# A change to a kernel

A Trainium2 kernel in Tile for eight cores. Each change is traced through the code before it is run; then its result is given, and at the end why.

## The inputs

From the reference program:

~~~python
D_MODEL = 1024
BATCH = 1
SEQ = 2048
DEPTH = 1
DEC_BATCH = 1
DEC_SEQ = 512
PAST_LEN = 128
MIX_WIDTH = D_MODEL
RET_WIDTH = MIX_WIDTH // 2
RET_HEADS = 4
RET_DK = RET_WIDTH // RET_HEADS
RET_DV = RET_WIDTH // RET_HEADS
RET_CHUNK = 128
MLA_HEADS = 8
MLA_D_NOPE = 64
MLA_D_ROPE = 32
MLA_D_V = (MIX_WIDTH - RET_WIDTH) // MLA_HEADS
MLA_Q_LORA = D_MODEL // 4
MLA_KV_LORA = D_MODEL // 8
MLA_BLOCK_Q = 128
N_EXPERTS = 16
EXPERT_FF = D_MODEL
EC_CAPACITY_FACTOR = 2
ROPE_BASE = 10000.0
LN_EPS = 1e-5
RMS_EPS = 1e-6
DN_ALPHA = (2.0 * DEPTH) ** 0.25
DN_BETA = (8.0 * DEPTH) ** -0.25
IN_COLS = 4 * RET_WIDTH + MLA_Q_LORA + MLA_KV_LORA + MLA_D_ROPE
kernel_name = "hymba_retnet_mla_ec_moe_encoder"
_drawn_inputs = setup_float32
def setup_float32(seed: int = 0) -> dict:
    key = jax.random.key(0)
    ks = jax.random.split(key, 24)
    f32 = jnp.float32
    nrm = lambda k, shape, scale: jax.random.normal(k, shape, f32) * scale
    decay_base = jnp.asarray(np.log(2.0 ** (5 + np.arange(RET_HEADS)) - 1.0), f32)
    return {
        "x_prompt": nrm(ks[0], (BATCH, SEQ, D_MODEL), 1.0),
        "x_sample": nrm(ks[1], (DEC_BATCH, DEC_SEQ, D_MODEL), 1.0),
        "w_in": nrm(ks[2], (DEPTH, D_MODEL, IN_COLS), D_MODEL ** -0.5),
        "ret_decay_fwd": decay_base[None] + nrm(ks[3], (DEPTH, RET_HEADS), 0.1),
        "ret_decay_bwd": decay_base[None] + nrm(ks[4], (DEPTH, RET_HEADS), 0.1),
        "ret_gn_w": 1.0 + nrm(ks[5], (DEPTH, RET_WIDTH), 0.01),
        "mla_q_norm_w": 1.0 + nrm(ks[6], (DEPTH, MLA_Q_LORA), 0.01),
        "mla_w_uq": nrm(ks[7], (DEPTH, MLA_Q_LORA, MLA_HEADS * (MLA_D_NOPE + MLA_D_ROPE)), MLA_Q_LORA ** -0.5),
        "mla_kv_norm_w": 1.0 + nrm(ks[8], (DEPTH, MLA_KV_LORA), 0.01),
        "mla_w_ukv": nrm(ks[9], (DEPTH, MLA_KV_LORA, MLA_HEADS * (MLA_D_NOPE + MLA_D_V)), MLA_KV_LORA ** -0.5),
        "mla_out_norm_w": 1.0 + nrm(ks[10], (DEPTH, MLA_HEADS * MLA_D_V), 0.01),
        "w_out": nrm(ks[11], (DEPTH, MIX_WIDTH, D_MODEL), MIX_WIDTH ** -0.5 * DN_BETA),
        "ln1_w": 1.0 + nrm(ks[12], (DEPTH, D_MODEL), 0.01),
        "ln1_b": nrm(ks[13], (DEPTH, D_MODEL), 0.01),
        "w_router": nrm(ks[14], (DEPTH, D_MODEL, N_EXPERTS), D_MODEL ** -0.5),
        "w_gate": nrm(ks[15], (DEPTH, N_EXPERTS, D_MODEL, EXPERT_FF), D_MODEL ** -0.5),
        "w_up": nrm(ks[16], (DEPTH, N_EXPERTS, D_MODEL, EXPERT_FF), D_MODEL ** -0.5),
        "w_down": nrm(ks[17], (DEPTH, N_EXPERTS, EXPERT_FF, D_MODEL), EXPERT_FF ** -0.5 * DN_BETA),
        "ln2_w": 1.0 + nrm(ks[18], (DEPTH, D_MODEL), 0.01),
        "ln2_b": nrm(ks[19], (DEPTH, D_MODEL), 0.01),
    }
def setup_float32(seed=0):
    import zlib
    import numpy as np
    out = dict(_drawn_inputs(seed))
    spreads = {}
    factors = {'ret_gn_w': 8.0,
     'mla_q_norm_w': 8.0,
     'mla_kv_norm_w': 7.296,
     'mla_out_norm_w': 8.0,
     'ln1_w': 4.835,
     'ln1_b': 5.082,
     'ln2_w': 5.783,
     'ln2_b': 5.681}
    for name, (base, spread) in spreads.items():
        noise = np.random.default_rng([zlib.crc32(name.encode()), seed]).standard_normal(out[name].shape)
        drawn = base * np.exp(spread * noise) if base else spread * noise
        out[name] = __import__('jax').numpy.asarray(drawn.astype(out[name].dtype))
    for name, factor in factors.items():
        out[name] = (out[name] * factor).astype(out[name].dtype)
    return out
def setup_inputs():
    return {k: jnp.asarray(v).astype(jnp.bfloat16) for k, v in setup_float32(0).items()}
~~~

## The kernel

This version passes the check below. Parts that the changes do not touch are left out, as marked.

~~~python
import math
import numpy as np
import concourse.bass as bass
from concourse import mybir
F32 = mybir.dt.float32
F16 = mybir.dt.float16
BF16 = mybir.dt.bfloat16
U32 = mybir.dt.uint32
ACTF = mybir.ActivationFunctionType
ALU = mybir.AluOpType
AX = mybir.AxisListType
GROUPS = [list(range(8))]
ALPHA = float(2.0 ** 0.25)
LN_EPS = 1e-5
RMS_EPS = 1e-6
ALL = ("core_a", "core_b", "hbm")
TN = (128, 128, 64)
TO = (0, 128, 256)
ROUNDS = 5
NC_ = 32
def input_shard_spec():
    return {
        "x_prompt": (None, ALL, None),
        "x_sample": (None, ALL, None),
        "w_gate": (None, ALL, None, None),
        "w_up": (None, ALL, None, None),
        "w_down": (None, ALL, None, None),
    }
def _tables():
    pos = np.zeros((8, 128, 3), np.float32)
    for r in range(8):
        for t in range(2):
            pos[r, :, t] = 256 * r + 128 * t + np.arange(128)
        pos[r, :64, 2] = 64 * r + np.arange(64)
    inv = (1.0 / (np.float32(10000.0) ** (np.arange(0, 128, 2, dtype=np.float32) / np.float32(128)))).astype(np.float32)
    ang = (pos[..., None] * inv).astype(np.float32).astype(np.float64)
    ropeN = np.stack([np.cos(ang), np.sin(ang)], axis=3).astype(np.float32)
    inv2 = (1.0 / (np.float32(10000.0) ** (np.arange(0, 32, 2, dtype=np.float32) / np.float32(32)))).astype(np.float32)
    ang2 = (pos[..., None] * inv2).astype(np.float32).astype(np.float64)
    sc = 96.0 ** -0.25
    c2, s2 = np.cos(ang2) * sc, np.sin(ang2) * sc
    ropeK = np.stack([np.concatenate([c2, c2], -1), np.concatenate([-s2, s2], -1)], axis=3).astype(np.float32)
    p320 = np.concatenate([pos[:, :, 0], pos[:, :, 1], pos[:, :64, 2]], axis=1)
    ang3 = (p320[:, None, :] * inv2[None, :, None]).astype(np.float32).astype(np.float64)
    cq, sq = np.cos(ang3) * sc, np.sin(ang3) * sc
    ropeQ = np.stack([np.tile(cq, (1, 8, 1)), np.tile(sq, (1, 8, 1))], axis=2).astype(np.float32)
    core = np.concatenate([ropeN.reshape(8, 128, -1), ropeK.reshape(8, 128, -1), ropeQ.reshape(8, 128, -1)], axis=2)
    j, R, i = np.meshgrid(np.arange(64), np.arange(8), np.arange(64), indexing="ij")
    ds = np.stack([(64 * r + i) - (64 * R + j) for r in range(8)]).astype(np.float32).reshape(8, 64, 512)
    dsp = np.zeros((8, 128, 512), np.float32)
# ... lines 51 to 58 left out
    cep = np.broadcast_to(ce.reshape(8, 1, 32), (8, 128, 32))
    core = np.concatenate([core, dsp, cep], axis=2).astype(np.float32)
    k, t, q = np.meshgrid(np.arange(128), np.arange(2), np.arange(256), indexing="ij")
    dp = (q - (128 * t + k)).astype(np.float32).reshape(128, 512)
    qi = np.broadcast_to(np.concatenate([np.arange(256) + 1.0, 256.0 - np.arange(256)])[None], (128, 512))
    kk = np.stack([255.0 - (np.arange(128)[:, None] + 128 * np.arange(2)), np.arange(128)[:, None] + 128.0 * np.arange(2)], axis=1)
    vals = np.zeros((128, 8, 3, 2), np.float32)
    for R_ in range(8):
        for t_ in range(3):
            vals[:, R_, t_, 0] = R_
            vals[:, R_, t_, 1] = 128 * t_ + np.arange(128)
    valp = vals[:, :, 0:2].reshape(128, 32)
    vals_ = vals[:, :, 2].reshape(128, 16)
    com = np.concatenate([dp, qi, kk.reshape(128, 4), valp, vals_], axis=1).astype(np.float32)
    h = np.zeros((128, 128 * 3 + 256), np.float16)
    h[:, 0:128] = np.eye(128)
    h[:, 128:256] = np.triu(np.ones((128, 128)), 1)
    h[:, 256:384] = 1.0
    h[:, 384:640] = np.arange(256)[None]
    return core, com, h
def kernel(tc, ins, outs):
    nc = tc.nc
    V, S, P, T = nc.vector, nc.scalar, nc.gpsimd, nc.tensor
    core_np, com_np, h_np = _tables()
    NCORE, NCOM = core_np.shape[2], com_np.shape[1]
    core_d = nc.inline_tensor(core_np.reshape(8 * 128, NCORE), name="tabcore")
    com_d = nc.inline_tensor(com_np, name="tabcom")
    h_d = nc.inline_tensor(h_np, name="tabh")
    pid = nc.sync.partition_id()
    x1_mine = nc.dram_tensor("x1_mine", [320 * 1024], F16)
    x1_all = nc.dram_tensor("x1_all", [2560 * 1024], F16)
    y_mine = nc.dram_tensor("y_mine", [2560 * 1024], BF16)
    fin_mine = nc.dram_tensor("fin_mine", [320 * 1024], BF16)
    fin_all = nc.dram_tensor("fin_all", [2560 * 1024], BF16)
    def bcast(out, in_, kind, pattern):
        with tc.collective(replica_groups=GROUPS, shared_outs=[out], sems=1) as cc:
            (recv,) = cc.sems
            inc = cc.remote_dma_broadcast_einops(out, in_, remote_sem=recv, **{kind: pattern})
            cc.wait_inc(recv, inc, acquire=[out])
    gp = tc.alloc_tile_pool(name="glob", bufs=1)
    psum = tc.alloc_tile_pool(name="psum", bufs=2, space=bass.MemoryType.PSUM)
    def pA():
        return psum.tile([128, 2, 512], F32, name="pA", tag="A", bufs=2)
    def pB(dt=F32):
        return psum.tile([128, 512 if dt == F32 else 1024], dt, name="pB", tag="B", bufs=2)
    def pO():
        return psum.tile([128, 512], F32, name="pO", tag="O", bufs=1)
    def pM(dt=F32):
        return psum.tile([128, 512 if dt == F32 else 1024], dt, name="pM", tag="M", bufs=1)
    com = gp.tile([128, NCOM], F32, name="com")
    hh = gp.tile([128, 640], F16, name="hh")
    ident, utri, ones, iota = hh[:, 0:128], hh[:, 128:256], hh[:, 256:384], hh[:, 384:640]
    X = gp.tile([128, 3, 1024], BF16, name="X")
    lnw = gp.tile([128, 4, 1024], BF16, name="lnw")
    x1 = gp.tile([128, 3, 1024], F16, name="x1")
    wr = gp.tile([128, 8, 16], BF16, name="wr")
    identb = gp.tile([128, 128], BF16, name="identb")
    identf = gp.tile([128, 128], F32, name="identf")
    mp = tc.alloc_tile_pool(name="mix", bufs=1)
    pp = tc.alloc_tile_pool(name="proj", bufs=1, side="right")
    core = pp.tile([128, NCORE], F32, name="core")
# ... lines 120 to 128 left out
    kk = com[:, 1024:1028]
    def rrow(ap):
        return ap.partition_broadcast(128)
    nc.sync.dma_start(out=hh[:], in_=h_d[:, :])
# ... lines 133 to 135 left out
    win = pp.tile([128, 8, 2464], BF16, name="win")
# ... lines 137 to 139 left out
    wuq = pp.tile([128, 2, 768], BF16, name="wuq")
    nc.sync.dma_start(out=wuq[:], in_=ins["mla_w_uq"][0].rearrange("(k p) c -> p k c", p=128))
    wukv = pp.tile([128, 8, 128], BF16, name="wukv")
    nc.sync.dma_start(out=wukv[:], in_=ins["mla_w_ukv"][0].rearrange("p (h c) -> p h c", h=8))
    ncol = mp.tile([128, 8], BF16, name="ncol")
# ... lines 145 to 147 left out
    ncf = mp.tile([128, 8], F32, name="ncf")
    V.tensor_copy(ncf[:, 0:7], ncol[:, 0:7])
    dec = mp.tile([128, 8], BF16, name="dec")
# ... lines 151 to 155 left out
    gnw = mp.tile([128, 512], BF16, name="gnw")
# ... lines 157 to 162 left out
    half = gp.tile([128, 8], F32, name="half")
    V.memset(half[:], -0.5)
    epsc = gp.tile([128, 2], F32, name="epsc")
    def rsqrt(out, in_, eps, tmp):
        n = in_.shape[0]
        P.tensor_scalar(tmp, in_, float(eps), None, op0=ALU.add)
        hv = half[0:n, 0:1]
        P.tensor_tensor(out, tmp, hv.to_broadcast(list(in_.shape)) if list(in_.shape) != [n, 1] else hv, op=ALU.pow)
    xT = pp.tile([128, 8, 320], BF16, name="xT")
    for t in range(3):
        tn = TN[t]
# ... lines 174 to 177 left out
        V.tensor_copy(xT[:, :, TO[t]:TO[t] + tn], tpv[:, :, 0:tn])
    def proj(out, t, c0, c1):
        tn = TN[t]
        for k in range(8):
            T.matmul(out, lhsT=xT[:, k, TO[t]:TO[t] + tn], rhs=win[:, k, c0:c1], start=(k == 0), stop=(k == 7))
    sqk = pp.tile([128, 8, 640], F16, name="sqk")
    sv = pp.tile([128, 8, 3, 65], F16, name="sv")
# ... lines 185 to 188 left out
    lat = pp.tile([128, 3, 384], F32, name="lat")
    krt = pp.tile([128, 3, 32], F32, name="krt")
    ms = pp.tile([128, 3, 2], F32, name="ms")
    mst = pp.tile([128, 3, 2], F32, name="mst")
    rs = pp.tile([128, 3, 2], F32, name="rs")
    junk = pp.tile([128, 512], F32, name="junk")
    V.memset(krt[:], 0.0)
    for t in range(3):
        tn = TN[t]
        pm = pA()[:, 0, :]
# ... lines 199 to 205 left out
    kra = pp.tile([128, 3, 32], F32, name="kra")
    krb = pp.tile([128, 3, 2, 16], F32, name="krb")
# ... lines 208 to 212 left out
    cqT = pp.tile([128, 2, 320], F16, name="cqT")
    ckT = pp.tile([128, 320], F16, name="ckT")
    for t in range(3):
        tn, to = TN[t], TO[t]
# ... lines 217 to 225 left out
    wrot = pp.tile([128, 2, 8, 96 - 32], BF16, name="wrot")
    wnop = pp.tile([128, 2, 512], BF16, name="wnop")
# ... lines 228 to 230 left out
    wrr = pp.tile([128, 2, 2, 256], BF16, name="wrr")
# ... lines 232 to 235 left out
    wkn = pp.tile([128, 2, 512], BF16, name="wkn")
# ... lines 237 to 247 left out
    for g in range(2):
# ... lines 249 to 252 left out
        t1 = pp.tile([128, 320], F32, name="t1", bufs=2)
        t2 = pp.tile([128, 320], F32, name="t2", bufs=2)
# ... lines 255 to 259 left out
        tn, to = TN[t], TO[t]
# ... lines 261 to 263 left out
    rqk = mp.tile([128, 8, 640], F16, name="rqk")
    rv = mp.tile([128, 8, 195], F16, name="rv")
# ... lines 266 to 268 left out
    qn = pp.tile([128, 3, 4, 2, 64], F16, name="qn")
    kn = pp.tile([128, 3, 4, 2, 64], F16, name="kn")
    vn = mp.tile([128, 3, 512], F16, name="vn")
    g2 = mp.tile([128, 3, 512], F16, name="g2")
    qT = mp.tile([128, 4, 320], F16, name="qT")
    kT = mp.tile([128, 4, 320], F16, name="kT")
    sks = mp.tile([128, 768], F16, name="sks")
    P.memset(sks[:], 0.0)
    for t in range(3):
        tn, to = TN[t], TO[t]
        cosb = ropeN[0:tn, t, 0, :].unsqueeze(1).unsqueeze(1).to_broadcast([tn, 4, 2, 64])
        sinb = ropeN[0:tn, t, 1, :].unsqueeze(1).to_broadcast([tn, 4, 64])
        for (dst, dT, c0) in ((qn, qT, 0), (kn, kT, 512)):
# ... lines 282 to 284 left out
            ta = pp.tile([128, 4, 2, 64], F32, name="ta", bufs=2)
            tb = pp.tile([128, 4, 2, 64], F32, name="tb", bufs=2)
# ... lines 287 to 298 left out
        pg = pB()
        proj(pg[0:tn, :], t, 1536, 2048)
        sg = pp.tile([128, 512], F16, name="sg", bufs=2)
# ... lines 302 to 305 left out
    lgt = mp.tile([128, 8], F32, name="lgt")
    lg = mp.tile([128, 8], F32, name="lg")
# ... lines 308 to 310 left out
    LS = float(128 ** -0.5)
    e1 = pp.tile([128, 512], F32, name="e1")
    e2 = pp.tile([128, 512], F32, name="e2")
    f1 = pp.tile([128, 512], F32, name="f1")
    f2 = pp.tile([128, 512], F32, name="f2")
# ... lines 316 to 319 left out
    Dm = mp.tile([128, 4, 512], F16, name="Dm")
    Ds = mp.tile([64, 4, 512], F16, name="Ds")
    qw = mp.tile([128, 2, 4, 256], F16, name="qw")
    kw = mp.tile([128, 2, 2, 4], F16, name="kw")
    co = mp.tile([128, 2, 4, 8], F32, name="co")
    lsb = mp.tile([128, 1], F32, name="lsb")
    V.memset(lsb[:], math.log(LS))
    for h in range(4):
        ea = pp.tile([128, 512], F32, name="ea", bufs=2)
# ... lines 329 to 331 left out
        eb = pp.tile([128, 512], F32, name="ea", bufs=2)
        V.tensor_scalar(eb[0:64, :], f1[0:64, :], lg[0:64, h:h + 1], None, op0=ALU.mult)
        V.scalar_tensor_tensor(eb[0:64, :], f2[0:64, :], lg[0:64, 4 + h:5 + h], eb[0:64, :], op0=ALU.mult, op1=ALU.add)
        S.activation(Ds[:, h, :], eb[0:64, :], ACTF.Exp, bias=lsb[0:64, :])
        for d in range(2):
# ... lines 337 to 341 left out
    kwt = [pp.tile([128, 2, 4, 128], F16, name=f"kwt{d}") for d in range(2)]
# ... lines 343 to 345 left out
    st = mp.tile([128, 8, 128], F16, name="st")
    for d in range(2):
        ps = pB()
        for h in range(4):
            for t in range(2):
                T.matmul(ps[:, 128 * h:128 * h + 128], lhsT=kwt[d][:, t, h, :], rhs=vn[:, t, 128 * h:128 * h + 128], start=(t == 0), stop=(t == 1))
        V.tensor_copy(st[:, 4 * d:4 * d + 4, :].rearrange("p h n -> p (h n)"), ps[:])
    pp.release()
    rp = tc.alloc_tile_pool(name="ret", bufs=1)
    wp = tc.alloc_tile_pool(name="wts", bufs=1, side="right")
    wout = rp.tile([128, 8, 1024], BF16, name="wout")
    nc.sync.dma_start(out=wout[:], in_=ins["w_out"][0].rearrange("(k p) c -> p k c", p=128))
    stA = rp.tile([128, 8, 1024], F16, name="stA")
    ksA = rp.tile([128, 8, 768], F16, name="ksA")
    bcast(ksA[:], sks[:], "repeat", "R p f -> S p R f")
    bcast(stA[:], st[:].rearrange("p h n -> p (h n)"), "repeat", "R p f -> S p R f")
    wgu = [[None, None], [None, None]]
    def load_w(pool, e, w):
        tl = pool.tile([128, 8, 1024], BF16, name=f"wgu{e}{w}")
        nc.sync.dma_start(out=tl[:], in_=ins[("w_gate", "w_up")[w]][0, e].rearrange("(k p) f -> p k f", p=128))
        wgu[e][w] = tl
    for e, w in ((0, 0), (0, 1), (1, 0)):
        load_w(wp, e, w)
    zt = rp.tile([128, 1024], BF16, name="zt")
    P.memset(zt[:], 0.0)
    ymv = y_mine[:].rearrange("(a p f) -> a p f", p=128, f=1024)
    for a in range(20):
        nc.sync.dma_start(out=ymv[a], in_=zt[:])
    nm = mp.tile([128, 20], F16, name="nm")
    so = mp.tile([128, 8, 3, 64], F16, name="so")
    P.memset(so[64:128, :, 2, :], 0.0)
    sQ = rp.tile([97, 512], F16, name="sQ")
    sK = rp.tile([97, 512], F16, name="sK")
    P.tensor_copy(sQ[0:96, :].rearrange("p (r n) -> p r n", r=8), rqk[0:96, :, 256:320])
    P.tensor_copy(sK[0:97, :].rearrange("p (r n) -> p r n", r=8), rqk[0:97, :, 576:640])
    def att_max_prompt(j):
        mx = rp.tile([128, 4, 2], F32, name="mx", bufs=2)
        for i in range(4):
            R, t = 2 * j + i // 2, i % 2
            for c in range(2):
                pa = pA()
                for u in range(2):
                    a = 4 * c + 2 * u
                    T.matmul(pa[:, u, :].rearrange("p (r n) -> p r n", r=2), lhsT=rqk[0:96, R, 128 * t:128 * t + 128], rhs=rqk[0:96, a:a + 2, 320:576], start=True, stop=True)
                V.reduce_max(mx[:, i, c:c + 1], pa[:].rearrange("p a b -> p (a b)"), axis=AX.X)
        V.tensor_reduce(nm[:, 4 * j:4 * j + 4], mx[:], axis=AX.X, op=ALU.max, negate=True)
        pr = pM()
        for i in range(4):
            T.matmul(pr[0:1, 128 * i:128 * i + 128], lhsT=nm[:, 4 * j + i:4 * j + i + 1], rhs=ident, start=True, stop=True)
        V.tensor_copy(rqk[96:97, 2 * j:2 * j + 2, 0:256], pr[0:1, :].rearrange("p (r n) -> p r n", r=2))
    def att_prompt(j):
        po = pO()
        pov = po[:].rearrange("p (i c) -> p i c", i=4)
        for kt in range(16):
            R, t = kt // 2, kt % 2
            pb = pB()
            T.matmul(pb[:].rearrange("p (r n) -> p r n", r=2), lhsT=rqk[0:97, R, 320 + 128 * t:448 + 128 * t], rhs=rqk[0:97, 2 * j:2 * j + 2, 0:256], start=True, stop=True)
            pt = rp.tile([128, 512], F16, name="pt", bufs=2)
            S.activation(pt[:], pb[:], ACTF.Exp)
            for i in range(4):
                T.matmul(pov[:, i, 0:65], lhsT=pt[:, 128 * i:128 * i + 128], rhs=rvv[:, R, t, :], start=(kt == 0 and i == 0), stop=(kt == 15), skip_group_check=True)
        rec = rp.tile([128, 4], F32, name="rec", bufs=2)
        V.reciprocal(rec[:], pov[:, :, 64])
        V.tensor_tensor(so[:, 2 * j:2 * j + 2, 0:2, :].rearrange("p r t c -> p r t c"), pov[:, :, 0:64].rearrange("p (r t) c -> p r t c", r=2), rec[:].rearrange("p (r t) -> p r t", r=2).unsqueeze(3).to_broadcast([128, 2, 2, 64]), op=ALU.mult)
    def att_sample():
        mx = rp.tile([128, 4], F32, name="mxs")
# ... lines 412 to 422 left out
        for R in range(8):
            pb = pB()
            T.matmul(pb[0:64, :], lhsT=sK[0:97, 64 * R:64 * R + 64], rhs=sQ[0:97, :], start=True, stop=True)
            pt = rp.tile([128, 512], F16, name="pt", bufs=2)
# ... lines 427 to 429 left out
        rec = rp.tile([64, 8], F32, name="recs")
# ... lines 431 to 436 left out
    ro = mp.tile([128, 8, 192], F16, name="ro")
    bcast(ro[:], so[:].rearrange("p s t c -> p s (t c)"), "rearrange", "R p S f -> S p R f")
    mixT = mp.tile([128, 8, 320], F16, name="mixT")
    pv = rp.tile([128, 8, 128], F16, name="pv")
    pc = pA()
    for d in range(2):
        for h in range(4):
            for R in range(8):
                dg = rp.tile([128, 128], F16, name="dg", bufs=6)
# ... lines 446 to 449 left out
    qx = [rp.tile([128, 4, 256], F16, name=f"qx{d}") for d in range(2)]
    for d in range(2):
        V.tensor_tensor(qx[d][:], qT[:, :, 0:256], qw[:, d, :, :], op=ALU.mult)
    Sm = rp.tile([128, 4, 512], F16, name="Sm")
# ... lines 454 to 458 left out
    Ss = rp.tile([64, 4, 512], F16, name="Ss")
    for h in range(4):
        pb = pB()
        for R in range(8):
            T.matmul(pb[0:64, 64 * R:64 * R + 64], lhsT=ksA[:, R, 64 * h:64 * h + 64], rhs=qT[:, h, 256:320], start=True, stop=True)
        V.tensor_tensor(Ss[:, h, :], pb[0:64, :], Ds[:, h, :], op=ALU.mult)
    for t in range(3):
        tn, to = TN[t], TO[t]
# ... lines 467 to 477 left out
        bs = rp.tile([128, 4, 6], F32, name="bs", bufs=2)
        mv = rp.tile([128, 4, 2], F32, name="mv", bufs=2)
        rt = rp.tile([128, 4], F32, name="rt", bufs=2)
        rst = rp.tile([128, 4], F32, name="rst", bufs=2)
        on = rp.tile([128, 512], F16, name="on", bufs=2)
# ... lines 483 to 490 left out
        for k in range(4):
            T.transpose(tp[:, 128 * k:128 * k + tn], on[0:tn, 128 * k:128 * k + 128], ident[0:tn, 0:tn])
        V.tensor_copy(mixT[:, 0:4, to:to + tn], tp[:, 0:512].rearrange("p (k n) -> p k n", k=4)[:, :, 0:tn])
    rov = ro[:].rearrange("p h (t c) -> p h t c", t=3)
    ms2 = rp.tile([128, 3], F32, name="ms2")
    mt2 = rp.tile([128, 3], F32, name="mt2")
    rs2 = rp.tile([128, 3], F32, name="rs2")
    for t in range(3):
        tn, to = TN[t], TO[t]
        jk = rp.tile([128, 8, 64], F16, name="jk", bufs=1)
        an = rp.tile([128, 8, 64], F16, name="an", bufs=2)
        S.activation(jk[0:tn], rov[0:tn, :, t, :], ACTF.Square, scale=float(512 ** -0.5), accum_out=ms2[0:tn, t:t + 1])
        rsqrt(rs2[0:tn, t:t + 1], ms2[0:tn, t:t + 1], RMS_EPS, mt2[0:tn, t:t + 1])
        V.tensor_scalar(an[0:tn], rov[0:tn, :, t, :], rs2[0:tn, t:t + 1], None, op0=ALU.mult)
        tp = pM(F16)
        for k in range(4):
            T.transpose(tp[:, 128 * k:128 * k + tn], an[0:tn, 2 * k:2 * k + 2, :].rearrange("p h c -> p (h c)"), ident[0:tn, 0:tn])
        for k in range(4):
            S.activation(mixT[:, 4 + k, to:to + tn], tp[:, 128 * k:128 * k + tn], ACTF.Copy, scale=ncf[:, 3 + k:4 + k])
    def layernorm(y, n, out, wi, pool):
        st_ = pool.tile([128, 2, 6], F32, name="lst", bufs=2)
        mv_ = pool.tile([128, 2], F32, name="lmv", bufs=2)
        r1 = pool.tile([128, 1], F32, name="lr1", bufs=2)
        r2 = pool.tile([128, 1], F32, name="lr2", bufs=2)
        for c in range(2):
            V.bn_stats(st_[0:n, c, :], y[0:n, 512 * c:512 * c + 512])
        V.bn_aggr(mv_[0:n, :], st_[0:n].rearrange("p a b -> p (a b)"))
        rsqrt(r2[0:n], mv_[0:n, 1:2], LN_EPS, r1[0:n])
        V.tensor_scalar(y[0:n, :], y[0:n, :], mv_[0:n, 0:1], r2[0:n], op0=ALU.subtract, op1=ALU.mult)
        V.tensor_tensor(y[0:n, :], y[0:n, :], lnw[0:n, wi, :], op=ALU.mult)
        V.tensor_tensor(out, y[0:n, :], lnw[0:n, wi + 1, :], op=ALU.add)
    affS = gp.tile([128, 8, 6], F32, name="affS")
    V.memset(affS[:], -1.0)
    x1v = x1_mine[:].rearrange("(n d) -> n d", d=1024)
    for t in range(3):
        tn, to = TN[t], TO[t]
        pm = pA()
        for c in range(2):
            for k in range(8):
                T.matmul(pm[0:tn, c, :], lhsT=mixT[:, k, to:to + tn], rhs=wout[:, k, 512 * c:512 * c + 512], start=(k == 0), stop=(k == 7))
        y = rp.tile([128, 1024], F32, name="y", bufs=1)
        V.scalar_tensor_tensor(y[0:tn, :], X[0:tn, t, :], ALPHA, pm[0:tn].rearrange("p a b -> p (a b)"), op0=ALU.mult, op1=ALU.add)
        layernorm(y, tn, x1[0:tn, t, :], 0, rp)
        nc.sync.dma_start(out=x1v[to:to + tn, :], in_=x1[0:tn, t, :])
        tp = pB(F16)
        for k in range(8):
            T.transpose(tp[:, 128 * k:128 * k + tn], x1[0:tn, t, 128 * k:128 * k + 128], ident[0:tn, 0:tn])
        x1T = rp.tile([128, 8, 128], F16, name="x1T", bufs=2)
        S.copy(x1T[:, :, 0:tn], tp[:].rearrange("p (k n) -> p k n", k=8)[:, :, 0:tn])
        pl = pM()
        for k in range(8):
            T.matmul(pl[0:tn, 0:16], lhsT=x1T[:, k, 0:tn], rhs=wr[:, k, :], start=(k == 0), stop=(k == 7))
        lm = rp.tile([128, 1], F32, name="lm", bufs=2)
        le = rp.tile([128, 16], F32, name="le", bufs=2)
        ls = rp.tile([128, 1], F32, name="ls", bufs=2)
        lr = rp.tile([128, 1], F32, name="lr", bufs=2)
        V.tensor_reduce(lm[0:tn], pl[0:tn, 0:16], axis=AX.X, op=ALU.max, negate=True)
        S.activation(le[0:tn], pl[0:tn, 0:16], ACTF.Exp, bias=lm[0:tn], accum_out=ls[0:tn])
        V.reciprocal(lr[0:tn], ls[0:tn])
        V.tensor_scalar(affS[0:tn, :, 2 * t:2 * t + 2], le[0:tn].rearrange("p (s e) -> p s e", e=2), lr[0:tn], None, op0=ALU.mult)
    affR = gp.tile([128, 8, 6], F32, name="affR")
    bcast(affR[:], affS[:], "rearrange", "R p S f -> S p R f")
    bcast(x1_all[:], x1_mine[:], "repeat", "R c -> S (R c)")
    rp.release()
    mp.release()
    ep = tc.alloc_tile_pool(name="moe", bufs=1)
    wd = [ep.tile([128, 8, 1024], BF16, name=f"wd{e}") for e in range(2)]
    for e in range(2):
        nc.sync.dma_start(out=wd[e][:], in_=ins["w_down"][0, e].rearrange("(k p) f -> p k f", p=128))
    load_w(ep, 1, 1)
    av = affR[:].rearrange("p r (t e) -> p r t e", t=3)
    af = ep.tile([128, 24, 2], F32, name="af")
    V.tensor_copy(af[:, 0:16, :].rearrange("p (r t) e -> p r t e", t=2), av[:, :, 0:2, :])
    V.tensor_copy(af[:, 16:24, :], av[:, :, 2, :])
    ones4 = ep.tile([128, 128], F16, name="ones4")
    V.memset(ones4[:], 4.0)
    thr = ep.tile([128, 4, 32], F32, name="thr")
    lo = ep.tile([128, 4], F32, name="lo")
    V.memset(lo[:], 0.0)
    itf = ep.tile([128, 32], F32, name="itf")
    V.tensor_scalar(itf[:], iota[:, 0:32], 1.0, None, op0=ALU.add)
    cmp = ep.tile([128, 24, 2, 32], F16, name="cmp")
    ge = ep.tile([128, 4, 32], F32, name="ge")
    nn = ep.tile([128, 4], F32, name="nn")
    step = 1.0
    for rd in range(ROUNDS):
        step = step / 32.0
        V.scalar_tensor_tensor(thr[:], itf[:].unsqueeze(1).to_broadcast([128, 4, 32]), float(step), lo[:].unsqueeze(2).to_broadcast([128, 4, 32]), op0=ALU.mult, op1=ALU.add)
        V.tensor_tensor(cmp[:, 0:16], af[:, 0:16, :].unsqueeze(3).to_broadcast([128, 16, 2, 32]), thr[:, 0:2, :].unsqueeze(1).to_broadcast([128, 16, 2, 32]), op=ALU.is_ge)
        V.tensor_tensor(cmp[:, 16:24], af[:, 16:24, :].unsqueeze(3).to_broadcast([128, 8, 2, 32]), thr[:, 2:4, :].unsqueeze(1).to_broadcast([128, 8, 2, 32]), op=ALU.is_ge)
        pc = pM()
        for c in range(16):
            T.matmul(pc[:, 0:64], lhsT=ones, rhs=cmp[:, c].rearrange("p e j -> p (e j)"), start=(c == 0), stop=(c == 15))
        for c in range(8):
            T.matmul(pc[:, 64:128], lhsT=ones4[:], rhs=cmp[:, 16 + c].rearrange("p e j -> p (e j)"), start=(c == 0), stop=(c == 7))
        V.tensor_scalar(ge[:].rearrange("p a b -> p (a b)"), pc[:, 0:128], 256.0, None, op0=ALU.is_ge)
        V.reduce_sum(nn[:], ge[:], axis=AX.X)
        V.scalar_tensor_tensor(lo[:], nn[:], float(step), lo[:], op0=ALU.mult, op1=ALU.add)
    mk = ep.tile([128, 4, 16], F16, name="mk")
    V.memset(mk[:], 0.0)
    V.tensor_tensor(mk[:, 0:2, :], af[:, 0:16, :].rearrange("p c e -> p e c"), lo[:, 0:2].unsqueeze(2).to_broadcast([128, 2, 16]), op=ALU.is_ge)
    V.tensor_tensor(mk[:, 2:4, 0:8], af[:, 16:24, :].rearrange("p c e -> p e c"), lo[:, 2:4].unsqueeze(2).to_broadcast([128, 2, 8]), op=ALU.is_ge)
    pc = pM()
    mkf = mk[:].rearrange("p a c -> p (a c)")
    T.matmul(pc[:, 0:64], lhsT=utri, rhs=mkf, start=True, stop=True)
    T.matmul(pc[:, 64:128], lhsT=ones, rhs=mkf, start=True, stop=True)
    tot = ep.tile([128, 64], F32, name="tot")
    inc_ = ep.tile([128, 4, 16], F32, name="inc")
    onf = ep.tile([128, 16], F32, name="onf")
    V.memset(onf[:], 1.0)
    V.tensor_copy(tot[:], pc[:, 64:128])
    for a in range(4):
        V.tensor_tensor_scan(inc_[:, a, :], onf[:], tot[:, 16 * a:16 * a + 16], 0.0, op0=ALU.mult, op1=ALU.add)
    pos = ep.tile([128, 64], F32, name="pos")
    V.tensor_tensor(pos[:], inc_[:].rearrange("p a c -> p (a c)"), tot[:], op=ALU.subtract)
    V.tensor_tensor(pos[:], pos[:], pc[:, 0:64], op=ALU.add)
    big = ep.tile([128, 64], F32, name="big")
    V.tensor_scalar(big[:], mkf, -4096.0, 4096.0, op0=ALU.mult, op1=ALU.add)
    V.tensor_tensor(pos[:], pos[:], big[:], op=ALU.add)
    posv = pos[:].rearrange("p (a c) -> p a c", a=4)
    vt = ep.tile([128, 24, 2, 4], F16, name="vt")
    for e in range(2):
        V.tensor_copy(vt[:, 0:16, e, 0:2], com[:, 1028:1060].rearrange("p (c v) -> p c v", v=2))
        V.tensor_copy(vt[:, 16:24, e, 0:2], com[:, 1060:1076].rearrange("p (c v) -> p c v", v=2))
    V.tensor_copy(vt[:, :, :, 2], af[:])
    V.tensor_tensor(vt[:, :, :, 3], af[:], vt[:, :, :, 2], op=ALU.subtract)
    pi = pO()
    first = True
    for e in range(2):
        for c in range(16):
            oh = ep.tile([128, 256], F16, name="oh", bufs=4)
            V.tensor_scalar(oh[:], iota, posv[:, e, c:c + 1], None, op0=ALU.is_equal)
            for hf in range(2):
                T.matmul(pi[:, 8 * (2 * e + hf):8 * (2 * e + hf) + 4], lhsT=oh[:, 128 * hf:128 * hf + 128], rhs=vt[:, c, e, :], start=first, stop=(c == 15), skip_group_check=True)
                first = False
    for c in range(8):
        oh = ep.tile([128, 256], F16, name="oh", bufs=4)
        for e in range(2):
            V.tensor_scalar(oh[:, 64 * e:64 * e + 64], iota[:, 0:64], posv[:, 2 + e, c:c + 1], None, op0=ALU.is_equal)
            T.matmul(pi[64 * e:64 * e + 64, 32:36], lhsT=oh[:, 64 * e:64 * e + 64], rhs=vt[:, 16 + c, e, :], start=False, stop=(c == 7), skip_group_check=True)
    iv = ep.tile([128, 5, 4], F32, name="iv")
    V.tensor_copy(iv[:], pi[:, 0:40].rearrange("p (a b) -> p a b", b=8)[:, :, 0:4])
    idf = ep.tile([128, 5], F32, name="idf")
    idx = ep.tile([128, 5], U32, name="idx")
    gate = ep.tile([128, 5], F32, name="gate")
    V.scalar_tensor_tensor(idf[:], iv[:, :, 0], 320.0, iv[:, :, 1], op0=ALU.mult, op1=ALU.add)
    V.tensor_copy(idx[:], idf[:])
    V.tensor_tensor(gate[:], iv[:, :, 2], iv[:, :, 3], op=ALU.add)
    xa2 = x1_all[:].rearrange("(n d) -> n d", d=1024)
    ym2 = y_mine[:].rearrange("(n d) -> n d", d=1024)
    xeT = ep.tile([128, 8, 2, 320], F16, name="xeT")
    for a in range(5):
        xe = ep.tile([128, 1024], F16, name="xe", bufs=3)
        P.indirect_dma_start(out=xe[:], out_offset=None, in_=xa2, in_offset=bass.IndirectOffsetOnAxis(ap=idx[:, a:a + 1], axis=0))
        tp = pB(F16)
        tpv = tp[:].rearrange("p (k n) -> p k n", k=8)
        for k in range(8):
            T.transpose(tpv[:, k, :], xe[:, 128 * k:128 * k + 128], ident)
        if a < 4:
            V.tensor_copy(xeT[:, :, a // 2, 128 * (a % 2):128 * (a % 2) + 128], tpv)
        else:
            V.tensor_copy(xeT[:, :, :, 256:320], tpv.rearrange("p k (e n) -> p k e n", e=2))
    yss = ep.tile([128, 1024], BF16, name="yss")
    for e in range(2):
        hT = ep.tile([128, 8, 320], BF16, name="hT", bufs=2)
        for f in range(8):
            pg = pA()
            for w in range(2):
                for k in range(8):
                    T.matmul(pg[:, w, 0:320], lhsT=wgu[e][w][:, k, 128 * f:128 * f + 128], rhs=xeT[:, k, e, :], start=(k == 0), stop=(k == 7))
            sg = ep.tile([128, 320], F32, name="sgl", bufs=2)
            S.activation(sg[:], pg[:, 0, 0:320], ACTF.Silu)
            V.tensor_tensor(hT[:, f, :], sg[:], pg[:, 1, 0:320], op=ALU.mult)
        for a in range(3):
            n = TN[a]
            q0 = 64 * e if a == 2 else 0
            py = pA()
            for c in range(2):
                for k in range(8):
                    T.matmul(py[q0:q0 + n, c, :], lhsT=hT[:, k, TO[a]:TO[a] + n], rhs=wd[e][:, k, 512 * c:512 * c + 512], start=(k == 0), stop=(k == 7))
            pyf = py[q0:q0 + n].rearrange("p a b -> p (a b)")
            if a < 2:
                ys = ep.tile([128, 1024], BF16, name="ys", bufs=2)
                V.tensor_scalar(ys[:], pyf, gate[:, 2 * e + a:2 * e + a + 1], None, op0=ALU.mult)
                col = 2 * e + a
                P.indirect_dma_start(out=ym2, out_offset=bass.IndirectOffsetOnAxis(ap=idx[:, col:col + 1], axis=0), in_=ys[:], in_offset=None, compute_op=ALU.add if e else ALU.bypass)
            else:
                ysm = ep.tile([64, 1024], BF16, name="ysm", bufs=2)
                ixs = ep.tile([64, 1], U32, name="ixs", bufs=2)
                V.tensor_copy(ixs[:], idx[q0:q0 + 64, 4:5])
                V.tensor_scalar(ysm[:], pyf, gate[q0:q0 + 64, 4:5], None, op0=ALU.mult)
                P.indirect_dma_start(out=ym2, out_offset=bass.IndirectOffsetOnAxis(ap=ixs[:], axis=0), in_=ysm[:], in_offset=None, compute_op=ALU.add if e else ALU.bypass)
    y_recv = nc.dram_tensor("y_recv", [2560 * 1024], BF16)
    bcast(y_recv[:], y_mine[:], "rearrange", "R (S c) -> S (R c)")
    yr = y_recv[:].rearrange("(r n d) -> n r d", r=8, d=1024)
    fv = fin_mine[:].rearrange("(n d) -> n d", d=1024)
    for t in range(3):
        tn, to = TN[t], TO[t]
        yb = ep.tile([128, 8, 1024], BF16, name="yb")
        nc.sync.dma_start(out=yb[0:tn], in_=yr[to:to + tn])
        pm = pA()
        for c in range(2):
            for R in range(8):
                T.matmul(pm[0:tn, c, :], lhsT=identb[0:tn, 0:tn], rhs=yb[0:tn, R, 512 * c:512 * c + 512], start=(R == 0), stop=(R == 7))
        y = ep.tile([128, 1024], F32, name="y2", bufs=1)
        V.scalar_tensor_tensor(y[0:tn, :], x1[0:tn, t, :], ALPHA, pm[0:tn].rearrange("p a b -> p (a b)"), op0=ALU.mult, op1=ALU.add)
        ob = ep.tile([128, 1024], BF16, name="ob", bufs=1)
        layernorm(y, tn, ob[0:tn, :], 2, ep)
        nc.sync.dma_start(out=fv[to:to + tn, :], in_=ob[0:tn, :])
    bcast(fin_all[:], fin_mine[:], "repeat", "R c -> S (R c)")
    fa = fin_all[:].rearrange("(r n d) -> r n d", r=8, d=1024)
    nc.sync.dma_start(out=outs[0][0].rearrange("(r n) d -> r n d", r=8), in_=fa[:, 0:256, :])
    nc.sync.dma_start(out=outs[1][0].rearrange("(r n) d -> r n d", r=8), in_=fa[:, 256:320, :])
    ep.release()
    wp.release()
    psum.release()
    gp.release()
~~~

## The check

Each version is built for the chip and then run in the instruction-level simulator with its race detector on. The run must end, and the outputs must be finite and agree with the reference within bounds. A version can fail by a data race, a semaphore race, a deadlock, NaN or inf, wrong values, a read of memory that it has not written, or a refusal by the build. The simulator fills memory that was never written with NaN and refuses most reads of bytes that still belong to an earlier tile. Tile gives a tile its slot at its first write; tiles of one tag take their slots in the order in which the code first writes them, while other ready work may be reordered; a deadlock over slots is found when the kernel is built. The race detector takes semaphore waits and drains, with what follows from them, as order. Queue order serves between TensorE's matmuls and transposes, except in the row-tile case below; on another engine it does not order a compute instruction's write after an earlier compute instruction's read, whatever the distance. It also counts as data races, when nothing orders them, two engines on one PSUM bank and 32-partition quadrant, reads included; two matmuls from different row tiles of one tiling mode into one bank and quadrant; and two Pool instructions in which different Q7 cores both read or both write the same 16 partitions, the cores being counted from each operand's start partition. A wait on an engine's compute instruction covers its earlier compute instructions. Most reads of SBUF or PSUM bytes last written under another tensor's name are refused, padding included.

## Change 1, to the kernel above

~~~diff
--- before.py
+++ after.py
@@ -65,8 +65,8 @@
     vals = np.zeros((128, 8, 3, 2), np.float32)
     for R_ in range(8):
         for t_ in range(3):
-            vals[:, R_, t_, 0] = R_
-            vals[:, R_, t_, 1] = 128 * t_ + np.arange(128)
+            vals[:, R_, t_, 0] = (t_ * 8 + R_) * 2 if t_ < 2 else 32 + R_
+            vals[:, R_, t_, 1] = np.arange(128)
     valp = vals[:, :, 0:2].reshape(128, 32)
     vals_ = vals[:, :, 2].reshape(128, 16)
     com = np.concatenate([dp, qi, kk.reshape(128, 4), valp, vals_], axis=1).astype(np.float32)
@@ -85,11 +85,8 @@
     com_d = nc.inline_tensor(com_np, name="tabcom")
     h_d = nc.inline_tensor(h_np, name="tabh")
     pid = nc.sync.partition_id()
-    x1_mine = nc.dram_tensor("x1_mine", [320 * 1024], F16)
     x1_all = nc.dram_tensor("x1_all", [2560 * 1024], F16)
-    y_mine = nc.dram_tensor("y_mine", [2560 * 1024], BF16)
-    fin_mine = nc.dram_tensor("fin_mine", [320 * 1024], BF16)
-    fin_all = nc.dram_tensor("fin_all", [2560 * 1024], BF16)
+    ym = [nc.dram_tensor(f"y_mine{c}", [2560 * 512], BF16) for c in range(2)]
     def bcast(out, in_, kind, pattern):
         with tc.collective(replica_groups=GROUPS, shared_outs=[out], sems=1) as cc:
             (recv,) = cc.sems
@@ -360,17 +357,20 @@
     bcast(ksA[:], sks[:], "repeat", "R p f -> S p R f")
     bcast(stA[:], st[:].rearrange("p h n -> p (h n)"), "repeat", "R p f -> S p R f")
     wgu = [[None, None], [None, None]]
-    def load_w(pool, e, w):
+    def load_w(pool, e, w, after=None):
         tl = pool.tile([128, 8, 1024], BF16, name=f"wgu{e}{w}")
+        if after is not None:
+            P.tensor_copy(tl[:, 0, 0:1], after)
         nc.sync.dma_start(out=tl[:], in_=ins[("w_gate", "w_up")[w]][0, e].rearrange("(k p) f -> p k f", p=128))
         wgu[e][w] = tl
     for e, w in ((0, 0), (0, 1), (1, 0)):
         load_w(wp, e, w)
     zt = rp.tile([128, 1024], BF16, name="zt")
     P.memset(zt[:], 0.0)
-    ymv = y_mine[:].rearrange("(a p f) -> a p f", p=128, f=1024)
-    for a in range(20):
-        nc.sync.dma_start(out=ymv[a], in_=zt[:])
+    for c in range(2):
+        ymv = ym[c][:].rearrange("(a p f) -> a p f", p=128, f=1024)
+        for a in range(10):
+            nc.sync.dma_start(out=ymv[a], in_=zt[:])
     nm = mp.tile([128, 20], F16, name="nm")
     so = mp.tile([128, 8, 3, 64], F16, name="so")
     P.memset(so[64:128, :, 2, :], 0.0)
@@ -521,7 +521,7 @@
         V.tensor_tensor(out, y[0:n, :], lnw[0:n, wi + 1, :], op=ALU.add)
     affS = gp.tile([128, 8, 6], F32, name="affS")
     V.memset(affS[:], -1.0)
-    x1v = x1_mine[:].rearrange("(n d) -> n d", d=1024)
+    xa2 = x1_all[:].rearrange("(n d) -> n d", d=1024)
     for t in range(3):
         tn, to = TN[t], TO[t]
         pm = pA()
@@ -531,7 +531,7 @@
         y = rp.tile([128, 1024], F32, name="y", bufs=1)
         V.scalar_tensor_tensor(y[0:tn, :], X[0:tn, t, :], ALPHA, pm[0:tn].rearrange("p a b -> p (a b)"), op0=ALU.mult, op1=ALU.add)
         layernorm(y, tn, x1[0:tn, t, :], 0, rp)
-        nc.sync.dma_start(out=x1v[to:to + tn, :], in_=x1[0:tn, t, :])
+        bcast(xa2[8 * to:8 * to + 8 * tn, :], x1[0:tn, t, :], "repeat", "R p f -> S (R p) f")
         tp = pB(F16)
         for k in range(8):
             T.transpose(tp[:, 128 * k:128 * k + tn], x1[0:tn, t, 128 * k:128 * k + 128], ident[0:tn, 0:tn])
@@ -550,14 +550,14 @@
         V.tensor_scalar(affS[0:tn, :, 2 * t:2 * t + 2], le[0:tn].rearrange("p (s e) -> p s e", e=2), lr[0:tn], None, op0=ALU.mult)
     affR = gp.tile([128, 8, 6], F32, name="affR")
     bcast(affR[:], affS[:], "rearrange", "R p S f -> S p R f")
-    bcast(x1_all[:], x1_mine[:], "repeat", "R c -> S (R c)")
     rp.release()
     mp.release()
     ep = tc.alloc_tile_pool(name="moe", bufs=1)
     wd = [ep.tile([128, 8, 1024], BF16, name=f"wd{e}") for e in range(2)]
     for e in range(2):
+        P.tensor_copy(wd[e][:, 0, 0:1], affR[:, 0, 0:1])
         nc.sync.dma_start(out=wd[e][:], in_=ins["w_down"][0, e].rearrange("(k p) f -> p k f", p=128))
-    load_w(ep, 1, 1)
+    load_w(ep, 1, 1, affR[:, 0, 0:1])
     av = affR[:].rearrange("p r (t e) -> p r t e", t=3)
     af = ep.tile([128, 24, 2], F32, name="af")
     V.tensor_copy(af[:, 0:16, :].rearrange("p (r t) e -> p r t e", t=2), av[:, :, 0:2, :])
@@ -633,11 +633,9 @@
     idf = ep.tile([128, 5], F32, name="idf")
     idx = ep.tile([128, 5], U32, name="idx")
     gate = ep.tile([128, 5], F32, name="gate")
-    V.scalar_tensor_tensor(idf[:], iv[:, :, 0], 320.0, iv[:, :, 1], op0=ALU.mult, op1=ALU.add)
+    V.scalar_tensor_tensor(idf[:], iv[:, :, 0], 64.0, iv[:, :, 1], op0=ALU.mult, op1=ALU.add)
     V.tensor_copy(idx[:], idf[:])
     V.tensor_tensor(gate[:], iv[:, :, 2], iv[:, :, 3], op=ALU.add)
-    xa2 = x1_all[:].rearrange("(n d) -> n d", d=1024)
-    ym2 = y_mine[:].rearrange("(n d) -> n d", d=1024)
     xeT = ep.tile([128, 8, 2, 320], F16, name="xeT")
     for a in range(5):
         xe = ep.tile([128, 1024], F16, name="xe", bufs=3)
@@ -650,9 +648,11 @@
             V.tensor_copy(xeT[:, :, a // 2, 128 * (a % 2):128 * (a % 2) + 128], tpv)
         else:
             V.tensor_copy(xeT[:, :, :, 256:320], tpv.rearrange("p k (e n) -> p k e n", e=2))
-    yss = ep.tile([128, 1024], BF16, name="yss")
+    ixs = ep.tile([64, 2], U32, name="ixs")
     for e in range(2):
-        hT = ep.tile([128, 8, 320], BF16, name="hT", bufs=2)
+        V.tensor_copy(ixs[:, e:e + 1], idx[64 * e:64 * e + 64, 4:5])
+    hT = [ep.tile([128, 8, 320], BF16, name=f"hT{e}") for e in range(2)]
+    for e in range(2):
         for f in range(8):
             pg = pA()
             for w in range(2):
@@ -660,48 +660,55 @@
                     T.matmul(pg[:, w, 0:320], lhsT=wgu[e][w][:, k, 128 * f:128 * f + 128], rhs=xeT[:, k, e, :], start=(k == 0), stop=(k == 7))
             sg = ep.tile([128, 320], F32, name="sgl", bufs=2)
             S.activation(sg[:], pg[:, 0, 0:320], ACTF.Silu)
-            V.tensor_tensor(hT[:, f, :], sg[:], pg[:, 1, 0:320], op=ALU.mult)
-        for a in range(3):
-            n = TN[a]
-            q0 = 64 * e if a == 2 else 0
-            py = pA()
-            for c in range(2):
+            V.tensor_tensor(hT[e][:, f, :], sg[:], pg[:, 1, 0:320], op=ALU.mult)
+    wp.release()
+    fp = tc.alloc_tile_pool(name="fin", bufs=1, side="right")
+    yr = {}
+    F = [fp.tile([128, 8, 1024], BF16, name=f"F{t}") for t in range(3)]
+    for c in range(2):
+        y2 = ym[c][:].rearrange("(n d) -> n d", d=512)
+        for a in (2, 0, 1):
+            for e in range(2):
+                n = TN[a]
+                q0 = 64 * e if a == 2 else 0
+                py = pB()
                 for k in range(8):
-                    T.matmul(py[q0:q0 + n, c, :], lhsT=hT[:, k, TO[a]:TO[a] + n], rhs=wd[e][:, k, 512 * c:512 * c + 512], start=(k == 0), stop=(k == 7))
-            pyf = py[q0:q0 + n].rearrange("p a b -> p (a b)")
-            if a < 2:
-                ys = ep.tile([128, 1024], BF16, name="ys", bufs=2)
-                V.tensor_scalar(ys[:], pyf, gate[:, 2 * e + a:2 * e + a + 1], None, op0=ALU.mult)
-                col = 2 * e + a
-                P.indirect_dma_start(out=ym2, out_offset=bass.IndirectOffsetOnAxis(ap=idx[:, col:col + 1], axis=0), in_=ys[:], in_offset=None, compute_op=ALU.add if e else ALU.bypass)
-            else:
-                ysm = ep.tile([64, 1024], BF16, name="ysm", bufs=2)
-                ixs = ep.tile([64, 1], U32, name="ixs", bufs=2)
-                V.tensor_copy(ixs[:], idx[q0:q0 + 64, 4:5])
-                V.tensor_scalar(ysm[:], pyf, gate[q0:q0 + 64, 4:5], None, op0=ALU.mult)
-                P.indirect_dma_start(out=ym2, out_offset=bass.IndirectOffsetOnAxis(ap=ixs[:], axis=0), in_=ysm[:], in_offset=None, compute_op=ALU.add if e else ALU.bypass)
-    y_recv = nc.dram_tensor("y_recv", [2560 * 1024], BF16)
-    bcast(y_recv[:], y_mine[:], "rearrange", "R (S c) -> S (R c)")
-    yr = y_recv[:].rearrange("(r n d) -> n r d", r=8, d=1024)
-    fv = fin_mine[:].rearrange("(n d) -> n d", d=1024)
-    for t in range(3):
+                    T.matmul(py[q0:q0 + n, :], lhsT=hT[e][:, k, TO[a]:TO[a] + n], rhs=wd[e][:, k, 512 * c:512 * c + 512], start=(k == 0), stop=(k == 7))
+                ys = ep.tile([128, 512], BF16, name="ys", bufs=4)
+                if a < 2:
+                    col = 2 * e + a
+                    gt, ix = gate[:, col:col + 1], idx[:, col:col + 1]
+                else:
+                    gt, ix = gate[q0:q0 + 64, 4:5], ixs[:, e:e + 1]
+                V.tensor_scalar(ys[0:n, :], py[q0:q0 + n, :], gt, None, op0=ALU.mult)
+                P.indirect_dma_start(out=y2, out_offset=bass.IndirectOffsetOnAxis(ap=ix, axis=0), in_=ys[0:n, :], in_offset=None, compute_op=ALU.add if e else ALU.bypass)
+        for t in (2, 0, 1):
+            tn, to = TN[t], TO[t]
+            yr[c, t] = ep.tile([128, 8, 512], BF16, name=f"yr{c}{t}")
+            bcast(yr[c, t][0:tn], y2[8 * to:8 * to + 8 * tn, :], "rearrange", "R (S p) f -> S p R f")
+    pms = {}
+    for c in range(2):
+        for t in (2, 0, 1):
+            tn, to = TN[t], TO[t]
+            if c == 0:
+                pms[t] = pA() if t < 2 else [pO(), pM()]
+            pt = pms[t][:, c, :] if t < 2 else pms[t][c][:]
+            for R in range(8):
+                T.matmul(pt[0:tn, :], lhsT=identb[0:tn, 0:tn], rhs=yr[c, t][0:tn, R, :], start=(R == 0), stop=(R == 7))
+    for t in (2, 0, 1):
         tn, to = TN[t], TO[t]
-        yb = ep.tile([128, 8, 1024], BF16, name="yb")
-        nc.sync.dma_start(out=yb[0:tn], in_=yr[to:to + tn])
-        pm = pA()
+        y = ep.tile([128, 1024], F32, name="y2", bufs=2)
         for c in range(2):
-            for R in range(8):
-                T.matmul(pm[0:tn, c, :], lhsT=identb[0:tn, 0:tn], rhs=yb[0:tn, R, 512 * c:512 * c + 512], start=(R == 0), stop=(R == 7))
-        y = ep.tile([128, 1024], F32, name="y2", bufs=1)
-        V.scalar_tensor_tensor(y[0:tn, :], x1[0:tn, t, :], ALPHA, pm[0:tn].rearrange("p a b -> p (a b)"), op0=ALU.mult, op1=ALU.add)
-        ob = ep.tile([128, 1024], BF16, name="ob", bufs=1)
+            pt = pms[t][:, c, :] if t < 2 else pms[t][c][:]
+            V.scalar_tensor_tensor(y[0:tn, 512 * c:512 * c + 512], x1[0:tn, t, 512 * c:512 * c + 512], ALPHA, pt[0:tn, :], op0=ALU.mult, op1=ALU.add)
+        ob = ep.tile([128, 1024], BF16, name="ob", bufs=2)
         layernorm(y, tn, ob[0:tn, :], 2, ep)
-        nc.sync.dma_start(out=fv[to:to + tn, :], in_=ob[0:tn, :])
-    bcast(fin_all[:], fin_mine[:], "repeat", "R c -> S (R c)")
-    fa = fin_all[:].rearrange("(r n d) -> r n d", r=8, d=1024)
-    nc.sync.dma_start(out=outs[0][0].rearrange("(r n) d -> r n d", r=8), in_=fa[:, 0:256, :])
-    nc.sync.dma_start(out=outs[1][0].rearrange("(r n) d -> r n d", r=8), in_=fa[:, 256:320, :])
+        bcast(F[t][0:tn], ob[0:tn, :], "repeat", "R p f -> S p R f")
+        if t < 2:
+            nc.sync.dma_start(out=outs[0][0].rearrange("(r n) d -> n r d", r=8)[128 * t:128 * t + 128], in_=F[t][:])
+        else:
+            nc.sync.dma_start(out=outs[1][0].rearrange("(r n) d -> n r d", r=8), in_=F[t][0:64])
     ep.release()
-    wp.release()
+    fp.release()
     psum.release()
     gp.release()
~~~

### Trace

1. The diff, in order.
   - `_tables`: the `vals` pair becomes (block number, partition).
   - DRAM: `x1_mine`, `y_mine`, `fin_mine` and `fin_all` go; `ym[0..1]` of 2560*512 BF16 come.
   - `load_w` takes `after`, a Pool copy into `tl[:, 0, 0:1]`; `zt` zeroes both `ym` tensors.
   - x1 is broadcast per `t` from SBUF into rows of `xa2`; the whole-tensor broadcast goes.
   - `wd` gets a Pool copy before each load.
   - `idf` uses 64.0; `yss` and `ysm` go; `ixs` becomes [64, 2]; `hT` becomes two named tiles.
   - `wp` is released early and pool `fp` opens on the right with `F0..F2`.
   - Down projection runs by c, a, e into tag B; `ys` is [128, 512], bufs=4; scatters go to `y2`.
   - Six `yr{c}{t}` tiles are received; the sums use tags A, O, M; `y2` and `ob` get bufs=2; the result is broadcast into `F[t]` and stored from there.

2. Index table. Does `idx` name the right row of the new layout? `bcast(xa2[8 * to:8 * to + 8 * tn, :], ..., "R p f -> S (R p) f")` puts token (R, t, p) at row 8*to + R*tn + p.
   - t=0, R=0: 0 + p; the table gives 0*64 + p.
   - t=1, R=3: 1024 + 384 + p; the table gives (8+3)*2 = 22, and 22*64 = 1408.
   - t=2, R=7: 2048 + 448 + p; the table gives 39*64 = 2496.

   All agree, and values up to 127 are exact in F16. For t=2 the partitions from 64 up keep affinity -1 from `V.memset(affS[:], -1.0)`, below any `lo`, so they are never selected. The index arithmetic closes.

3. Zeroing. Each `ym[c]` holds 2560*512 = 1310720 elements; ten writes of 128*1024 = 131072 cover exactly that. Every row exists before the first scatter.

4. Gating copies. `P.tensor_copy(tl[:, 0, 0:1], after)` reads `affR` in SBUF (F32) and writes BF16 in SBUF, legal for Pool, which touches no PSUM here. The DMA that follows overwrites the same bytes of the same tile, a dependency that Tile tracks. `affR` is written by its broadcast earlier in the code.

5. PSUM. Tags: A is 2 slots of 2 banks, B 2, O 1, M 1, which makes 8 banks. In the last phase `pms[0]` and `pms[1]` take the two A slots, and `pms[2]` takes O and M. Order of first writes at c=0: t=2 (`pO`), t=0, t=1; M is first written at c=1. `py` with q0=64 starts at partition 64 and writes 64 partitions in one 2 KiB bank. No slot waits for a later use of itself, and each group is complete in its own bank.

6. Operands of the scatter. For a=2, `ixs[:, e]` holds the 64 indices copied from partitions 64*e on, `gate[q0:q0 + 64, 4:5]` starts on the same partition as `py[q0:q0 + n]`, and the output is `ys[0:64]`. There is one PSUM tensor input and one SBUF pointer scalar, legal for VectorE. `ys[0:n]` is written before it is read.

7. Order of the scatters. The base issued all e=0 writes (`ALU.bypass`) and then all e=1 adds. Now the order for each c is (2,e0), (2,e1), (0,e0), (0,e1), (1,e0), (1,e1). Can an e0 bypass follow an e1 add on one row? a=2 rows are sample rows, apart from the prompt rows, and one tile covers all 64 slots of each expert, so they are safe. For the prompt, a token with slot below 128 in expert 1 and slot 128 or above in expert 0 gets `0 + y1` at (0,e1), and then (1,e0) replaces the row with `y0`. The contribution `y1` is lost. It needs a token chosen by both experts that lies between the two experts' middle positions. Whether the inputs have such tokens, and enough of them to break the bounds, cannot be counted here. This stays a real fault of values that depends on the data.

8. Receives. `"R (S p) f -> S p R f"` on rows 8*to to 8*to + 8*tn: destination S takes its tn rows from every R into `yr[c, t][0:tn]`, and the sum reads only `[0:tn]`. `F[2]` is written on 0:64 and read on 0:64. No unwritten bytes are read.

9. Space. `yr` adds 6 * 8192 B and `fp` takes 3 * 16384 B, so the total is worth forming. The limit is 224 KiB less the 16 KiB descriptor scratch, about 208 KiB = 212992 B per partition, as the Trainium skill's SBUF page states.
   - `gp` (open to the end): com 4304, hh 1280, X 6144, lnw 8192, x1 6144, wr 256, identb 256, identf 512, half and epsc 64, affS and affR 384; about 27.5 KB (27552 B with 32-byte rounding).
   - `fp`: 49152. It replaces `wp`, also 49152, so the right side does not grow.
   - Left for `ep`: 212992 - 27552 - 49152 = 136288 B.

10. `ep`, by name and bufs:
    - wd0, wd1: 32768; wgu11: 16384; sum 49152
    - six yr: 49152; sum 98304
    - xeT 10240, hT0 and hT1 10240; sum 118784
    - xe 3 * 2048; sum 124928
    - y2 2 * 4096; sum 133120
    - ys 4 * 1024; sum 137216, already above 136288
    - ob 4096, sgl 2560, oh 2048, cmp 3072; sum 148992
    - about 3.8 KB of small tiles; near 152800 B.

    The excess is about 16.5 KB, not a close call.

11. Could names share bytes? `yr{c}{t}` are six names in a pool with bufs=1, and `wd{e}` in the passing code shows distinct names holding distinct slots, since both weights are live together. `ep.release()` stands after the last use, and `fp` opens while `ep` is open, so wd, xeT, xe and cmp keep their room beside `yr` and `F`.

12. Is the limit consistent with the base? Its `ep` had yb 16384, yss 2048, ysm 4096, one y2 and one ob, and no yr: about 120 KB, under 136288. The mixer phase has mp near 53.3 KB and rp near 81.4 KB from the printed lines, about 134.8 KB beside the same `gp` and `wp`, so it fits below 136288. A 208 KiB limit agrees with the passing kernel. The partly unseen `_tables` and `att_sample` do not touch `ep`.

13. Weighing. The space excess is met at build time on every schedule; the scatter order of step 7 would matter only in a run. The remaining places closed. The forecast is a refusal by the build for lack of SBUF in the last phase, with lost expert sums as the next fault behind it.

Verdict before the run: the build refuses it (chance of passing: 10 in 100).

### Result

The version was refused by the build.

~~~text
ValueError: Not enough space for pool "moe" with 149.21875 kb per partition, max_allocated=0 in MemoryType.SB. There was 132.9375 kb per partition left
Pool allocated at kernel.py:617
~~~

## Trying a fix

Steps 9 to 11 found this: pool "moe" asks for 149.21875 kb where 132.9375 is left, 16.28125 too much. A repair must let `yr` tiles take the finished `xeT`, `wgu11` and `wd0` slots. The scatter order of step 7 is mended by swapping the loops.

~~~diff
--- before.py
+++ after.py
@@ -668,6 +668,6 @@
     for c in range(2):
         y2 = ym[c][:].rearrange("(n d) -> n d", d=512)
-        for a in (2, 0, 1):
-            for e in range(2):
+        for e in range(2):
+            for a in (2, 0, 1):
                 n = TN[a]
                 q0 = 64 * e if a == 2 else 0
@@ -685,5 +685,5 @@
         for t in (2, 0, 1):
             tn, to = TN[t], TO[t]
-            yr[c, t] = ep.tile([128, 8, 512], BF16, name=f"yr{c}{t}")
+            yr[c, t] = ep.tile([128, 8, 512], BF16, name={(0, 0): "xeT", (0, 1): "wgu11", (1, 1): "wd0"}.get((c, t), f"yr{c}{t}"))
             bcast(yr[c, t][0:tn], y2[8 * to:8 * to + 8 * tn, :], "rearrange", "R (S p) f -> S p R f")
     pms = {}
~~~

Three 8 kb tiles move into larger slots, so "moe" needs 125.21875 kb of 132.9375. Every use of `xeT` and `wgu11` precedes the c=0 receives, and every use of `wd0` precedes the c=1 receives, so no slot wait closes a cycle. With e outermost, each bypass precedes every add. The risk left is in the sliced broadcasts and in the remote writes into reused slots, which the refusal kept from being tried. Chance of passing: 77 in 100.

The patched version passed the check.

The run confirms that the reused slots fit and that the sliced broadcasts pass; the patched version was not run on a chip. The patch cures the shortage and gives up three private `yr` slots. No run tested the loop swap alone. "A repair must let" is too strong, since a shorter-lived pool would also free bytes. "Each bypass precedes every add" holds only within one `c`.

## Why change 1 failed

A pool's whole demand must fit in what is left when it opens, as the message shows, and distinct names in a `bufs=1` pool, with no `tag=` or `offset=` given, hold distinct bytes, as the code's tiles and Tile's tag rule have it. Before the change one `yb` served all three `t` in turn, and `y2` and `ob` had one buffer each. The build stops here before any value or order is tested.

On a chip. The build refuses this version, so no program exists and nothing reaches a chip.

The trace in hindsight. The forecast was right. Steps 9 and 10 decided it; step 10's "near 152800 B" is exactly the message's demand. Step 9 is false by a little: "Left for `ep`: 212992 - 27552 - 49152 = 136288 B", where the message gives 136128 B. Steps 10 and 12 repeat 136288, so step 10's "about 16.5 KB" is 16672 B by the message. Step 12's "rp near 81.4 KB" recounts to 81696 B on the printed lines, and part of `att_sample` is left out. Step 7's order of bypass after add is gone in the patched version, but both edits were run together. The result settles that space is met first.

To carry over. When a change splits a buffer into several differently named tiles or raises a tile's `bufs`, add up that pool in bytes with everything open beside it, and note which tiles could take the slot of a finished tile or live in a pool opened after an earlier release.
